# A change to a kernel

A Trainium2 kernel in raw Bass. Each change is traced through the code before it is run; then its result is given, and at the end why.

## The inputs

From the reference program:

~~~python
D_MODEL = 1024
BATCH = 1
SEQ = 1024
DEPTH = 2
DEC_BATCH = 8
DEC_SEQ = 4
PAST_LEN = 8192
PAGE_SIZE = 128
MIX_W = D_MODEL
N_MIXERS = 4
BRANCH_W = MIX_W // N_MIXERS
S5_CH = 16
S5_GROUPS = BRANCH_W // S5_CH
S5_STATE = 64
HGRN_HEADS = 4
HGRN_DK = 64
HGRN_DV = BRANCH_W // HGRN_HEADS
MLSTM_HEADS = 4
MLSTM_DH = BRANCH_W // MLSTM_HEADS
RET_HEADS = 4
RET_DK = 32
RET_DV = BRANCH_W // RET_HEADS
ROPE_BASE = 10000.0
CHUNK = 64
EPS = 1e-6
LOGI_PAD = -1e30
PROJ_SIZES = (
    BRANCH_W, BRANCH_W,
    HGRN_HEADS * HGRN_DK, HGRN_HEADS * HGRN_DK, BRANCH_W, BRANCH_W,
    BRANCH_W, BRANCH_W, BRANCH_W, BRANCH_W, MLSTM_HEADS, MLSTM_HEADS, BRANCH_W,
    RET_HEADS * RET_DK, RET_HEADS * RET_DK, BRANCH_W, BRANCH_W,
)
D_IN = sum(PROJ_SIZES)
kernel_name = 'hymba_style_s5_hgrn2_mlstm_retnet_step'
~~~

The reference program's inputs, by name, type and shape:

~~~text
x_prompt: float32 [1, 1024, 1024]
x_sample: float32 [8, 4, 1024]
state_s5_re: float32 [2, 8, 16, 64]
state_s5_im: float32 [2, 8, 16, 64]
state_hgrn: float32 [2, 8, 4, 64, 64]
state_mlstm_C: float32 [2, 8, 4, 64, 64]
state_mlstm_n: float32 [2, 8, 4, 64]
state_mlstm_m: float32 [2, 8, 4]
state_ret: float32 [2, 8, 4, 32, 64]
norm_w: float32 [2, 1024]
w_in: float32 [2, 1024, 3592]
w_out: float32 [2, 1024, 1024]
final_norm_w: float32 [1024]
s5_lambda_re: float32 [2, 16, 64]
s5_lambda_im: float32 [2, 16, 64]
s5_B_re: float32 [2, 16, 64, 16]
s5_B_im: float32 [2, 16, 64, 16]
s5_C_re: float32 [2, 16, 16, 64]
s5_C_im: float32 [2, 16, 16, 64]
s5_D: float32 [2, 256]
s5_log_dt: float32 [2, 16]
s5_w_glu: float32 [2, 256, 256]
hgrn_lb_logits: float32 [2, 256]
mlstm_b_i: float32 [2, 4]
mlstm_b_f: float32 [2, 4]
~~~

## The kernel

This version passes the check below. Parts that the changes do not touch are left out, as marked.

~~~python
from contextlib import ExitStack
import numpy as np
import concourse.bass as bass
from concourse import mybir
F32 = mybir.dt.float32
F32R = mybir.dt.float32r
U8 = mybir.dt.uint8
ALU = mybir.AluOpType
ACT = mybir.ActivationFunctionType
AX = mybir.AxisListType.X
P = 128
D = 1024
# ... lines 13 to 20 left out
NCH = HALF // CH
# ... lines 22 to 33 left out
BLOCK = {b[0]: b for b in BLOCKS}
# ... lines 35 to 43 left out
    def at(self, key):
        return self.sem, self.value[key]
# ... lines 46 to 53 left out
class Bank:
# ... lines 55 to 57 left out
        self.free = Signal(nc, ctx, name + "_free", uses)
    def claim(self, pe, key):
        i = self.full.keys.index(key)
        if i:
            pe.wait_ge(*self.free.at(self.full.keys[i - 1]))
# ... lines 63 to 87 left out
    at = [i for i, x in enumerate(a) if isinstance(x[1], tuple) and x[1][0] != "take"]
# ... lines 89 to 95 left out
def make_plan(parts):
    passes = range(2 * DEPTH)
    def project(n, br, after=None):
# ... lines 99 to 109 left out
    def mix(n, br):
# ... lines 111 to 113 left out
        if br == "hg":
            out += [((br, n, 0), x) for x in ("A0", "AX", "A1")]
            for c in cs:
# ... lines 117 to 122 left out
                out += [((br, n, c - 1), "D")] * (c > 0)
                out += [((br, n, c), "I")] * (c == NCH)
                out += [((br, n, c), "C")]
# ... lines 126 to 128 left out
            out += [((br, n, cs[-1]), "D")]
            return out
        for c in cs:
            out.append(((br, n, c), "B0"))
            if c:
                out.append(((br, n, c - 1), "D"))
            out += [((br, n, c), "I")] * (c == NCH)
            out += [((br, n, c), "C"), ((br, n, c), "N")]
            out += [((br, n, c), "S")] * (c == NCH)
        return out + [((br, n, cs[-1]), "D")]
    def norm(n):
        out = []
        for t in range(NCH + n % 2):
            ahead = [t + 1] if n == 0 else [NCH] if t == 1 else []
            out += [(("prenorm", n), u) for u in ([0] if n == t == 0 else []) + ahead if u < NCH + n % 2]
            out.append((("norm", n), t))
        return out
    def with_rows(half, n):
        at = (1, 2, 3, 6)
# ... lines 148 to 157 left out
    def s5set(l):
        return [(("s5set", l), x) for x in ("e", "e2", "e3", "b", "va", "vb", "wa", "wb") + SET_PIECES + ("s",)] if "s5" in parts else []
    def s5(n, stages):
        return [(("s5", n), x) for x in stages] if "s5" in parts else []
    def s5_beside(n):
# ... lines 163 to 169 left out
        upto("hg_i", 3 if n % 2 == 0 else 4)
# ... lines 171 to 177 left out
        upto("hg_g", 2)
        return out + s5(n, "z") + todo
    first = norm(0)
    if "s5" in parts:
        first = first[:3] + [(("s5set", 0), "p")] + first[3:] + [(("s5set", 0), "p2"), (("s5set", 0), "p3")]
    head = mix(0, "hg")
    k = head.index((("hg", 0, 0), "B0")) if head else 0
    plan = first + spread(project(0, "hg", {"hg_f": [(("hgpre", 0), None)]}), s5set(0)[:8]) + head[:1] + s5set(0)[8:12] + head[1:k] + s5set(0)[12:]
    head = head[k:]
    filler = []
    for n in passes:
        plan += weave(head, filler + project(n, "ml", {"ml_ifg": [(("mlpre", n), None)]}))
        plan += [(("mlpre", n), "store")] if "ml" in parts else []
        beside = project(n, "rt")
        for t in range(NCH) if n + 1 not in passes and beside else ():
            k = beside.index((("proj", n, "rt_v"), ("mm", (n, "rt_v", t))))
            beside.insert(k + 1, (("final",), t))
        plan += weave(mix(n, "ml"), beside)
        half = project(n, "s5", {"s5_x": s5(n, "u")})
        if n + 1 in passes:
            plan += weave(mix(n, "rt"), with_rows(half, n + 1) + norm(n + 1))
            plan += s5_beside(n)
            head = mix(n + 1, "hg")
            filler, rest = outs(n), s5set(1) if n == 0 else []
            if rest:
                filler = spread(filler[:13], rest[:8]) + filler[13:14] + rest[8:10] + filler[14:15] + rest[10:12] + filler[15:] + rest[12:]
        else:
            done = [(("final",), t) for t in range(2 * NCH + 1)]
            a = [(("last",), (0,) + k) for k in LAST_ORDER]
            m = mix(n, "rt")
            k = m.index((("rt", n, NCH), "I")) if m else 0
            plan += weave(m[:k], half + a[:6])
            plan += s5(n, "w") + a[6:9] + s5(n, ["w2"]) + a[9:12] + s5(n, ["w3"]) + a[12:14] + m[k:k + 1] + s5(n, "y") + a[14:15] + m[k + 1:] + s5(n, "s") + a[15:17]
            plan += s5(n, "g") + a[17:18] + s5(n, "z") + a[18:]
            for t in range(NCH + 1):
# ... lines 213 to 218 stand in the diff
SLEV = [2, 1]
DLEV = [16, 8, 4, 2, 1]
DB = 32
CONST = {}
def constants():
# ... lines 224 to 230 left out
    parts = {
        "ident": np.eye(P),
# ... lines 233 to 243 left out
    at, cols = 0, []
# ... lines 245 to 269 left out
def trunk_kernel(nc, inp, out, parts=("hg", "ml", "rt", "s5")):
    plan = make_plan(parts)
    ctx = ExitStack()
    with ctx:
        def sb(name, shape, dt=F32):
            return ctx.enter_context(nc.sbuf_tensor(name, shape, dt))
# ... lines 276 to 285 left out
        steps = list(dict.fromkeys(s for s, _ in plan))
        norm_tiles = [(s[1], t) for s in steps if s[0] == "norm" for t in tiles_of(s[1])]
# ... lines 288 to 290 left out
        in_blocks = [s[1:] for s in steps if s[0] == "proj"]
        pieces = [part[1] for s, part in plan if s[0] == "proj" and part[0] == "mm"]
        out_pieces = [k for s in steps if s[0] == "out" for k in outs_of(s[1])]
        w_loads, proj_uses = [], []
        for s, part in plan:
            if s[0] == "norm":
                proj_uses += [("norm", s[1], part, g) for g in range(2)]
            elif s[0] == "proj" and part[0] == "mm":
# ... lines 299 to 305 left out
            elif s[0] == "s5set" and part in SET_PIECES:
# ... lines 307 to 316 left out
        mixes = [s for s in steps if s[0] in ("hg", "ml", "rt")]
# ... lines 318 to 327 left out
        for s, part in plan:
# ... lines 329 to 362 left out
        psum = ctx.enter_context(nc.psum_tensor("psum", [P, 8, 512], F32))
        PB = [Bank(nc, ctx, f"proj{i}", [k for k in proj_uses if bank_of[k] == i], psum[:, i, :]) for i in range(3)]
        scores = Bank(nc, ctx, "scores", score_keys, psum[:, 3:5, :])
        outb = Bank(nc, ctx, "outb", mixes, psum[:, 5, :])
        aux = Bank(nc, ctx, "aux", aux_keys, psum[:, 6, :])
        upd = Bank(nc, ctx, "upd", upd_keys, psum[:, 7, :])
        const = sb("const", [P, inp["c_packed"].shape[1]])
        cm = sb("cm", [P, inp["c_masks"].shape[1]], U8)
        def C(name):
            at, rows, width = CONST[name]
            return const[0:rows, at:at + width]
        ident = C("ident")
# ... lines 375 to 426 left out
        R1.at = 0
        hq, hk, hcum = R1.take(2 * W), R1.take(2 * W), R1.take(2 * W)
        hv, hgate = R1.take(5, 256), R1.take(5, 256)
        at = R1.at
        E = R1.take(10, 2 * CH)
        R1.at = at
        hf, hu = R1.take(2 * W), R1.take(2 * W)
        R1.at = 0
        rq, rk = R1.take(4, W), R1.take(W)
        rv, rgate = R1.take(5, 256), R1.take(5, 256)
        at = R1.at
        rtab, rtmp = R1.take(4, W), R1.take(2, HALF)
        R1.at = at
# ... lines 440 to 445 left out
        R2.at = 0
# ... lines 447 to 449 left out
        at = R2.at
        ct = [R2.take(8 * 9 * 16) for _ in range(2)]
        R2.at = at
        cWT = R2.take(8, 2, P)
        cK = cW.rearrange("p r q s c -> p (r q s c)")[0:16, :].rearrange("p (g x) -> p g x", g=16)
        R2.at = 0
        ux, U = R2.take(2, W), R2.take(16, 72)
        sG = R2.take(2, 8, 64)
        at = R2.at
        sX, sE = R2.take(2, 8, 65), R2.take(2, 8, 64)
        R2.at = at
        yT = R2.take(2, W)
        R2.at = at + 8 * 65 * 2 + 1024
        sMx = R2.take(16 * P)
        sWT, sT = sMx.rearrange("p (q r x) -> p q r x", q=8, r=2), sMx.rearrange("p (g x) -> p g x", g=16)
        at = R2.at
        sV = R2.take(2, 8, P)
        R2.at = at
        stmp = [R2.take(8, 64) for _ in range(2)]
        R2.at = at
        yg = R2.take(2, W)
        R2.at = at + 2048
# ... lines 472 to 525 left out
        h_done = signal("h_done", norm_tiles + final_tiles[:NCH])
# ... lines 527 to 566 left out
        y_done = signal("y_done", mixes)
# ... lines 568 to 612 left out
        def before(keys, key, back=1):
# ... lines 614 to 635 left out
        def by_chunk(buf, j, at, ln, rows=slice(0, P)):
# ... lines 637 to 644 left out
        def weight_columns(k):
# ... lines 646 to 648 left out
            _, c0, width, _, _ = BLOCK[k[1]]
            return inp["w_in"][l][:, c0:c0 + width], width
        @block.sync
        def _(sp):
            def load_x(k):
# ... lines 654 to 659 left out
                if prev is not None:
                    if prev in final_tiles:
                        sp.wait_ge(*y_out[tslot[prev]].at(prev))
                    else:
                        sp.wait_ge(*PB[bank_of[("norm",) + prev + (1,)]].full.at(("norm",) + prev + (1,)))
# ... lines 665 to 668 left out
                if mls:
                    sp.wait_ge(*y_done.at(mls[-1]))
# ... lines 671 to 680 left out
            def norm_weights(n):
                src = inp["final_norm_w"] if n == "final" else inp["norm_w"][n // 2]
                sp.dma_start(normw[:, :], src.rearrange("(o d) -> o d", o=1).broadcast_to([P, D])).then_inc(*nw_in.inc(n))
# ... lines 684 to 690 left out
            sp.dma_start(param_rows[0:4, 4, :], inp["s5_D"].rearrange("l (j p) -> (l j) p", p=P)).then_inc(*row_in.inc("D"))
            sp.dma_start(const[:, :], inp["c_packed"]).then_inc(*const_in.inc("packed"))
# ... lines 693 to 704 left out
            for s, part in plan:
# ... lines 706 to 719 left out
                elif s[0] == "s5set" and part == "s":
# ... lines 721 to 726 left out
                    sp.wait_ge(*PB[bank_of[s + ("t3", 0)]].free.at(s + ("t3", 0)))
                    sp.dma_start(WTm[l], cWT.rearrange("p q r x -> p (q r x)")).then_inc(*set_out.inc(s + (2,)))
                    for a in range(2):
                        sp.wait_ge(*PB[bank_of[s + ("k1", a)]].free.at(s + ("k1", a)))
# ... lines 731 to 733 left out
                elif s[0] == "s5" and part == "u":
# ... lines 735 to 738 left out
                    if n % 2 == 0:
                        sp.wait_ge(*set_out.at(("s5set", l, 10)))
                        sp.wait_ge(*set_zero.at(set_zero.keys[-1]))
                    mls = [m for m in mixes if m[0] == "ml" and m[1] == n]
                    if mls:
                        sp.wait_ge(*y_done.at(mls[-1]))
# ... lines 745 to 757 left out
                    if odd:
                        sp.wait_ge(*outb.full.at([m for m in hg_mixes if m[1] == n][-1]))
# ... lines 760 to 788 left out
                elif s[0] == "proj" and part == ("mm", pieces_of_block(*s[1:])[0]):
# ... lines 790 to 799 left out
                    if s[2] == "ml_ifg" and n % 2:
                        if n // 2:
                            sp.wait_ge(*pre_dve.at(("mlpre", n - 2, 0)))
# ... lines 803 to 809 left out
                    if s[2] == "rt_qk":
                        m = [m for m in hg_mixes if m[1] == n]
                        if m:
                            sp.wait_ge(*y_done.at(m[-1]))
                        else:
                            sp.wait_ge(*PB[bank_of[("norm", n, tiles_of(n)[-1], 1)]].full.at(("norm", n, tiles_of(n)[-1], 1)))
# ... lines 816 to 880 left out
                elif s[0] == "final":
                    if part < NCH:
                        kk = ("final", part)
                        sp.wait_ge(*h_done.at(kk))
# ... lines 885 to 903 left out
        def _(pool):
# ... lines 905 to 920 left out
            def power(k):
# ... lines 922 to 926 left out
                nc.gpsimd.tensor_scalar(rstd[:, s:s + 1], ssq[:, s:s + 1], 1.0 / D, EPS, ALU.mult, ALU.add).then_inc(*pool_done.inc())
# ... lines 928 to 937 left out
                    nc.gpsimd.tensor_scalar(rs[0:T, :], mv[0:T, :, 1], EPS if s[0] == "rt" else 4 * EPS, 4.0,
                                            ALU.add, ALU.mult).then_inc(*pool_done.inc())
# ... lines 940 to 945 left out
        def _(act):
# ... lines 947 to 993 left out
            act.wait_ge(*row_in.at("D"))
# ... lines 995 to 999 left out
            nc.scalar.activation(s5d[:, :, :], aux.t[:, 52:56].rearrange("p (l j) -> p l j", l=DEPTH), ACT.Copy).then_inc(*params.inc("D"))
            act.wait_ge(*params.at("D"))
# ... lines 1002 to 1006 left out
            def take_piece(k):
# ... lines 1008 to 1013 left out
                if k == (n, "s5_x", 0, 0):
# ... lines 1015 to 1017 left out
                    if not n:
                        act.wait_ge(*set_out.at(("s5set", 0, 10)))
# ... lines 1020 to 1069 left out
                elif name in ("hg_i", "rt_v"):
                    for src, c in columns(k, 0, 256):
                        nc.scalar.activation((hv if name == "hg_i" else rv)[0:ln, at, c], src, ACT.Copy).then_inc(*(done if c.stop == 256 else act_done.inc()))
            for s, part in plan:
# ... lines 1074 to 1098 left out
                elif s[0] == "s5set" and part == "p2":
# ... lines 1100 to 1105 left out
                    nc.scalar.activation(cs, ph, ACT.Sin, scale=-0.5, bias=C("halfpi")).then_inc(*vec_act.inc("sin"))
                elif s[0] == "s5set" and part == "e":
                    l = s[1]
                    act.wait_ge(*aux.full.at(s + ("C",)))
# ... lines 1110 to 1229 left out
                elif s in hg_evac.value and part == "P":
                    act.wait_ge(*scores.full.at(s + (0,)))
                    if before(mixes, s):
                        act.wait_ge(*outb.full.at(before(mixes, s)))
# ... lines 1234 to 1243 left out
                elif s in mixes and part == "B0":
                    br, n, c = s
                    T = chunk_len(c)
                    turn, tk = aux.t, s + ("turn",)
                    if br == "hg" and 0 < c < NCH:
                        act.wait_ge(*upd.full.at((br, n, c - 1, "U")))
                    elif before(mixes, s):
                        act.wait_ge(*y_done.at(before(mixes, s)))
                    act.wait_ge(*aux.full.at(tk))
                    if br == "ml":
# ... lines 1254 to 1262 left out
                        for h in range(4):
                            nc.scalar.activation(kT[0:T, h * 64:h * 64 + 64], turn[0:T, h * 64:h * 64 + 64], ACT.Copy,
                                                 scale=small[0:T, 12 + h:13 + h]).then_inc(*(aux.free.inc(tk) if h == 3 else act_done.inc()))
# ... lines 1266 to 1269 left out
                    elif br == "hg":
                        nc.scalar.activation(small[0:T, 0:4], turn[0:T, 256:260], ACT.Copy).then_inc(*act_done.inc())
                        nc.scalar.activation(kT[0:T, :], turn[0:T, 0:256], ACT.Copy).then_inc(*aux.free.inc(tk))
                    else:
                        nc.scalar.activation(kT[0:T, 0:128], turn[0:T, 0:128], ACT.Copy).then_inc(*aux.free.inc(tk))
# ... lines 1275 to 1295 left out
        def _(dve):
# ... lines 1297 to 1317 left out
            def scale_rows(k):
# ... lines 1319 to 1329 left out
                nc.vector.scalar_tensor_tensor(v, v, rstd[0:r, sl:sl + 1], normw[0:r, :].rearrange("p (a x) -> p a x", a=2),
                                               ALU.mult, ALU.mult).then_inc(*h_done.inc(k))
# ... lines 1332 to 1378 left out
            for s, part in plan:
# ... lines 1380 to 1394 left out
                elif s[0] == "proj" and part[0] == "mm":
                    n = s[1]
                    if part[1] == pieces_of_block(n, "ml_ifg")[0]:
                        if n:
                            dve.wait_ge(*y_done.at([m for m in mixes if m[1] < n and m[0] == "ml"][-1]))
                        if s5n and n < 2:
                            dve.wait_ge(*set_out.at(("s5set", n, 10)))
                        nc.vector.memset(mq, 0.0).then_inc(*dve_done.inc())
                        nc.vector.memset(mvv[:, :, :, 64:65], 1.0).then_inc(*ml_clear.inc(n))
                    if part[1] == (n, "rt_qk", 0, 0):
                        if n and n % 2 == 0:
                            dve.wait_ge(*ps_out.at([q for q in last_prompt if q[0] == "rt" and q[1] < n][-1] + (0,)))
# ... lines 1407 to 1412 left out
                elif s[0] == "s5set" and part in ("p", "p2", "p3", "e", "e2", "e3", "b", "va", "vb", "wa", "wb"):
# ... lines 1414 to 1435 left out
                    if part == "p":
                        dve.wait_ge(*params.at("D"))
# ... lines 1438 to 1557 left out
                    elif part == "b":
# ... lines 1559 to 1562 left out
                        dve.wait_ge(*aux.free.at(s + ("C",)))
# ... lines 1564 to 1573 left out
                elif s[0] == "s5" and part == "u":
                    n = s[1]
                    if s == s5n[0]:
                        dve.wait_ge(*set_out.at(("s5set", 0, 10)))
# ... lines 1578 to 1692 left out
                elif s[0] == "hgpre":
# ... lines 1694 to 1708 left out
                    for lo, hi, at in ((0, HALF, 0), (HALF, 2 * HALF, 0), (2 * HALF, 2 * W, HALF))[:2 + n % 2]:
                        nc.vector.tensor_tensor_scan(hcum[:, lo:hi], C("reset")[:, at:at + hi - lo], hcum[:, lo:hi], 0.0, ALU.mult, ALU.add).then_inc(*dve_done.inc())
# ... lines 1711 to 1716 left out
                elif s[0] == "mlpre" and part is None:
# ... lines 1718 to 1722 left out
                    if n % 2 == 0:
                        if n:
                            dve.wait_ge(*ps_out.at([q for q in last_prompt if q[0] == "ml" and q[1] < n][-1] + (7,)))
# ... lines 1726 to 1730 left out
                    nc.vector.tensor_tensor_scan(cum, C("reset")[0:4, 0:Wn], lf, 0.0, ALU.mult, ALU.add).then_inc(*dve_done.inc())
# ... lines 1732 to 1769 left out
                elif s in mixes and part == "A1":
# ... lines 1771 to 1791 left out
                    if prev:
                        dve.wait_ge(*outb.full.at(prev))
                    nc.vector.tensor_tensor(decayed_q(c), E[:, 8, 0:2 * T].rearrange("p (o x) -> p o x", o=1).broadcast_to([P, 2, 2 * T]),
                                            q2, ALU.mult).then_inc(*hg_qd.inc(s))
                elif s in hg_mixes and part == "P":
# ... lines 1797 to 1802 left out
                    if c == NCH:
                        dve.wait_ge(*outb.full.at(before(mixes, s)))
# ... lines 1805 to 1822 left out
                elif s in mixes and part == "B0" and s[0] != "hg":
# ... lines 1824 to 1827 left out
                    if prev:
                        dve.wait_ge(*outb.full.at(prev))
# ... lines 1830 to 1846 left out
                elif s in mixes and part in ("I", "S"):
# ... lines 1848 to 1850 left out
                    def expand(h):
                        vs = (v_all[0:TS, c, h * 64:h * 64 + 64] if v_all is not None else mvv[0:TS, c, h, 0:64])
                        nc.vector.tensor_tensor(vexp[h % 2].rearrange("p (b v) -> p b v", b=NB),
                                                vs.rearrange("p (o v) -> p o v", o=1).broadcast_to([TS, NB, 64]),
                                                C("bmask").rearrange("p (b o) -> p b o", o=1).broadcast_to([TS, NB, 64]), ALU.mult).then_inc(*vexp_done.inc(s + (h,)))
# ... lines 1856 to 1877 left out
                    if br == "rt":
                        nc.vector.tensor_scalar(sst[:, 0, :, 0:64], sst[:, 0, :, 0:64], C("gam")[:, 1:2], None, ALU.mult).then_inc(*dve_done.inc())
# ... lines 1880 to 1885 left out
                elif s in mixes and part == "N":
# ... lines 1887 to 1891 left out
                    dv = 65 if br == "ml" else 64
                    v_all = {"hg": hv, "rt": rv}.get(br)
                    dve.wait_ge(*outb.full.at(s))
# ... lines 1895 to 1898 left out
                    if br == "ml":
# ... lines 1900 to 1905 left out
                        nc.vector.tensor_tensor(num, num, outb.t[0:T, 0:260].rearrange("p (h v) -> p h v", h=4), ALU.add).then_inc(*outb.free.inc(s))
                        dve.wait_ge(*outb.free.at(s))
# ... lines 1908 to 1918 left out
                    else:
                        src = outb.t[0:T, 0:256].rearrange("p (h v) -> p h v", h=4)
# ... lines 1921 to 1927 left out
                    for h in range(4):
                        nc.vector.scalar_tensor_tensor(yf[:, h, :], src[:, h, :], mv[0:T, h, 0:1], gate[:, h, :], ALU.subtract, ALU.mult).then_inc(
                            *(outb.free.inc(s) if h == 3 and br != "ml" else dve_done.inc()))
                    if nb == 1:
                        dve.wait_ge(*upd.full.at(s + ("U",)))
                        if br == "rt":
                            nc.vector.tensor_tensor(S_rt[:, :], S_rt[:, :], upd.t[:, 0:64], ALU.add).then_inc(*dve_done.inc())
                            settle()
                            nc.vector.tensor_scalar(S_rt[:, :], S_rt[:, :], C("gam")[:, 0:1], None, ALU.mult).then_inc(*upd.free.inc(s + ("U",)))
# ... lines 1937 to 1944 left out
                    if br != "ml":
                        dve.wait_ge(*outb.free.at(s))
                    dve.wait_ge(*rs_done.at(s))
                    nc.vector.tensor_tensor(yf, yf, rs[0:T, :].rearrange("p (h o) -> p h o", o=1).broadcast_to([T, 4, 64]), ALU.mult).then_inc(*y_done.inc(s))
# ... lines 1949 to 1978 left out
        def _(pe):
            pe.wait_ge(*const_in.at("packed"))
            pe.wait_ge(*dt_rows.at("wide"))
            for k, (rows_, at_) in enumerate(((16, 0), (16, 16), (16, 32), (4, 48), (4, 52))):
                mm = nc.tensor.transpose(aux.t[:, at_:at_ + rows_], param_rows[0:rows_, k, :], ident[0:rows_, 0:rows_])
# ... lines 1984 to 1989 stand in the diff
                        pe.wait_ge(*h_done.at((s[1], t)))
                        for g in range(2):
                            u = ("norm", s[1], t, g)
                            bank = PB[bank_of[u]]
                            bank.claim(pe, u)
                            for k in range(4):
                                mm = nc.tensor.transpose(bank.t[:, k * P:k * P + r], tile_rows((s[1], t))[0:r, g, k * P:(k + 1) * P],
                                                         ident[0:r, 0:r])
                            mm.then_inc(*bank.full.inc(u))
                elif s[0] == "proj" and part[0] in ("mm", "mm2"):
                    b, n = s[1:], s[1]
                    pe.wait_ge(*whi_done.at(b))
                    sl = hslot[b]
                    for k in [part[1]]:
                        bank = PB[bank_of[k]]
                        if part[0] == "mm":
                            bank.claim(pe, k)
                        if part[0] == "mm" and k == [q for q in pieces if q[:2] == b][0]:
                            for t in tiles_of(n):
                                for g in range(2):
                                    u = ("norm", n, t, g)
                                    pe.wait_ge(*PB[bank_of[u]].free.at(u))
                        for kt in range(*((0, 4) if part[0] == "mm" else (4, KT)) if long_piece(k) else (KT,)):
# ... lines 2013 to 2020 left out
                            for x, w in ((hhi, whi), (hhi, wlo), (hlo, whi)):
                                first, last = kt == 0 and w is whi and x is hhi, kt == KT - 1 and x is hlo
                                if BLOCK[b[1]][3] == "ch":
                                    _, c0, ln = piece_psum(k)
# ... lines 2025 to 2033 left out
                elif s[0] == "s5set" and part == "e":
                    k = s + ("C",)
                    aux.claim(pe, k)
                    pe.wait_ge(*set_in.at(s + (7,)))
                    for ri in range(2):
                        for f in range(2):
                            mm = nc.tensor.transpose(aux.t[:, (2 * ri + f) * P:(2 * ri + f + 1) * P], cCn[:, ri, f, :], ident)
                    mm.then_inc(*aux.full.inc(k))
                elif s[0] == "s5set" and part in SET_PIECES:
                    i = int(part[1])
                    banks = [PB[bank_of[s + (part, a)]] for a in range(1 + (part[0] == "k"))]
                    pe.wait_ge(*set_dve.at(s + ("W",)))
                    for a, bank in enumerate(banks):
                        bank.claim(pe, s + (part, a))
                    if part[0] == "t":
                        for q in range(4):
                            mm = nc.tensor.transpose(banks[0].t[:, q * P:(q + 1) * P], cW[:, i // 2, i % 2 * 4 + q].rearrange("p s c -> p (s c)"), ident)
# ... lines 2051 to 2060 left out
                elif s[0] == "s5" and part == "w":
# ... lines 2062 to 2065 left out
                    scores.claim(pe, s + (0,))
# ... lines 2067 to 2072 left out
                    if odd:
                        upd.claim(pe, s + ("w",))
# ... lines 2075 to 2078 left out
                                                          U[:, 8 * a + q, 64:72], start=True, stop=True)
                        pe.wait_ge(*s5_xi.at(s + (1, 1)))
                        for ri in range(2):
                            mm = nc.tensor.transpose(upd.t[:, P + P * ri:2 * P + P * ri], state_rows[:, 0, ri, :], ident)
                        mm.then_inc(*upd.full.inc(s + ("w",)))
                elif s[0] == "s5" and part == "y":
                    odd = s[1] % 2
                    pe.wait_ge(*s5_in["T"].at(s))
                    pe.wait_ge(*s5_in["V"].at(s))
                    pe.wait_ge(*s5_rot.at(s))
                    def both_halves(out, T_cols, b0, X):
                        for q in range(8):
                            for a in range(2):
                                nc.tensor.matmul(out(q, a), U[:, 8 * a + q, b0], sT[:, 8 * a + q, T_cols], start=True, stop=False)
                            for ri in range(2):
                                for a in range(2):
                                    h = slice(64 * a, 64 * a + 64)
                                    v = slice(0, T_cols.stop - T_cols.start)
                                    yield nc.tensor.matmul(out(q, a), X(h, ri, q), sV[h, ri, q, v], start=False, stop=ri == 1)
                    scores.claim(pe, s + (1,))
                    *_, mm = both_halves(lambda q, a: scores.t[64 * a:64 * a + 64, q // 4, q % 4 * P:(q % 4 + 1) * P], slice(0, P), slice(0, 64), lambda h, ri, q: sX[h, ri, q, 0:64])
                    mm.then_inc(*scores.full.inc(s + (1,)))
                    if odd:
                        upd.claim(pe, s + ("y",))
                        *_, mm = both_halves(lambda q, a: upd.t[64 * a:64 * a + NB, q * 64:(q + 1) * 64], slice(64, P), slice(64, 72), lambda h, ri, q: sX0[h, ri, q, :])
                        mm.then_inc(*upd.full.inc(s + ("y",)))
                        aux.claim(pe, s + ("y",))
                        for ri in range(2):
                            nc.tensor.transpose(aux.t[0:8, P * ri:P + P * ri], s5x[:, ri, :], ident)
                            mm = nc.tensor.transpose(aux.t[0:64, 2 * P + P * ri:3 * P + P * ri], sXf[:, ri].rearrange("p b q -> p (b q)"), ident)
                        mm.then_inc(*aux.full.inc(s + ("y",)))
                elif s[0] == "s5" and part == "s":
                    odd = s[1] % 2
                    def turned(out, rows_, nb, steps_):
                        for a in range(2):
                            for t in range(steps_):
                                yield nc.tensor.transpose(out(a, t), rows_[64 * a:64 * a + nb, t * P:(t + 1) * P], ident[64 * a:64 * a + nb, 64 * a:64 * a + nb])
                    pe.wait_ge(*scores.free.at(s + (1,)))
                    scores.claim(pe, s + ("t",))
                    *_, mm = turned(lambda a, t: scores.t[:, a, t * 64:(t + 1) * 64], Yall, 64, 8)
                    mm.then_inc(*scores.full.inc(s + ("t",)))
                    if odd:
                        pe.wait_ge(*upd.free.at(s + ("y",)))
                        aux.claim(pe, s + ("t",))
                        upd.claim(pe, s + ("t",))
                        *m, mm = turned(lambda a, t: (aux, upd)[a].t[:, t * NB:(t + 1) * NB], Ys, NB, DSEQ)
                        m[DSEQ - 1].then_inc(*aux.full.inc(s + ("t",)))
                        mm.then_inc(*upd.full.inc(s + ("t",)))
                elif s[0] == "s5" and part == "z":
                    odd = s[1] % 2
                    pe.wait_ge(*s5_in["G"].at(s))
                    pe.wait_ge(*s5_dve.at(s + ("gelu",)))
                    scores.claim(pe, s + (2,))
                    for j in range(2):
                        for kt in range(2):
                            mm = nc.tensor.matmul(scores.t[:, j, :], wglu[:, kt, j * P:(j + 1) * P], yg[:, kt, 0:HALF], start=kt == 0, stop=kt == 1)
                    mm.then_inc(*scores.full.inc(s + (2,)))
                    if odd:
                        upd.claim(pe, s + ("glu",))
                        for j in range(2):
                            for kt in range(2):
                                mm = nc.tensor.matmul(upd.t[:, j * TS:(j + 1) * TS], wglu[:, kt, j * P:(j + 1) * P], yg[:, kt, HALF:W], start=kt == 0, stop=kt == 1)
                        mm.then_inc(*upd.full.inc(s + ("glu",)))
                elif s[0] == "mlpre" and part is None:
                    n = s[1]
                    scores.claim(pe, s + (0,))
                    for k in [k for k in pieces if k[:2] == (n, "ml_ifg")]:
                        pe.wait_ge(*PB[bank_of[k]].free.at(k))
                    for t in range(NCH):
                        for i in range(2):
                            mm = nc.tensor.transpose(scores.t[0:4, i, t * P:(t + 1) * P], ifc[:, t, 4 * i:4 * i + 4], ident)
                    mm.then_inc(*scores.full.inc(s + (0,)))
                    if n % 2:
                        upd.claim(pe, s + ("s",))
                        for i in range(2):
                            mm = nc.tensor.transpose(upd.t[0:4, TS * i:TS * i + TS], ifc[0:TS, NCH, 4 * i:4 * i + 4], ident[0:TS, 0:TS])
                        mm.then_inc(*upd.full.inc(s + ("s",)))
                elif s in mixes and part in ("B0", "I", "C", "S"):
# ... lines 2157 to 2160 left out
                    dv = 65 if br == "ml" else 64
                    def v(h):
                        if br == "ml":
                            return mvv[0:T, c, h, :]
                        return (hv if br == "hg" else rv)[0:T, c, h * 64:h * 64 + 64]
                    def q(h):
                        if br == "hg":
                            return decayed_q(c)[:, h % 2, h // 2 * T:h // 2 * T + T]
                        return (rq if br == "rt" else mq)[:, h, cc]
                    def state(h, b=None):
                        j = 0 if br == "rt" else h // 2
                        if b is not None:
                            return sst[:, j, b, 0:dv]
                        return S_rt[:, :] if br == "rt" else (S_hg if br == "hg" else S_ml)[:, j, :]
                    def score_bank(j):
                        scores.claim(pe, s + (j,))
# ... lines 2177 to 2190 left out
                        elif br == "rt":
                            mm = nc.tensor.matmul(scores.t[0:T, 0, 0:4 * T].rearrange("p (h t) -> p h t", h=4), rk[:, cc], rq[:, :, cc], start=True, stop=True)
                        else:
                            for i in range(2):
                                nc.tensor.matmul(scores.t[0:T, 0, i * 2 * T:(i + 1) * 2 * T].rearrange("p (h t) -> p h t", h=2),
                                                 mk[:, i, cc], mq[:, 2 * i:2 * i + 2, cc], start=True, stop=True)
                            for h in range(4):
                                mm = nc.tensor.matmul(scores.t[0:T, 1, h * T:(h + 1) * T], ident[0:4, h:h + 1].broadcast_to([4, T]),
                                                      rows[:, A_, cc], start=True, stop=True)
                        mm.then_inc(*scores.full.inc(s + (j,)))
                    tk = s + ("turn",)
                    if part == "B0":
                        if br == "hg":
                            pe.wait_ge(*hg_prod.at(s))
                        elif br == "rt":
                            pe.wait_ge(*rot_done.at(n))
                        else:
                            pe.wait_ge(*pre_dve.at(("mlpre", n, 0)))
                        if c in (0, NCH):
                            for k in [k for k in pieces if k[0] == n and k[1] in ("hg_i", "rt_v", "ml_v", "ml_k", "ml_q") and k[1][:2] == br]:
                                pe.wait_ge(*PB[bank_of[k]].free.at(k))
                        aux.claim(pe, tk)
                        if br == "rt":
                            mm = nc.tensor.transpose(aux.t[0:T, 0:P], rk[:, cc], ident)
                        else:
                            for j in range(2):
                                src = E[:, 7, j * T:j * T + T] if br == "hg" else mk[:, j, cc]
                                mm = nc.tensor.transpose(aux.t[0:T, j * P:(j + 1) * P], src, ident)
                        if br == "hg":
                            for j in range(2):
                                mm = nc.tensor.matmul(aux.t[0:T, 256 + 2 * j:258 + 2 * j], E[:, 9, j * T:j * T + T], C("headsel"), start=True, stop=True)
                        if br == "ml":
                            for i, slot in enumerate((G_, SP_, M_, WK_)):
                                nc.tensor.transpose(aux.t[0:T, 256 + 4 * i:260 + 4 * i], rows[:, slot, cc], ident[0:4, 0:4])
                            nb = NB if sample else 1
                            for j in range(2):
                                lhs = C("selj")[:, j * P:(j + 1) * P]
                                last = rows[:, SP_, HALF + DSEQ - 1:W:DSEQ] if sample else rows[:, SP_, cc.stop - 1:cc.stop]
                                mm = nc.tensor.matmul(aux.t[:, 272 + nb * j:272 + nb * (j + 1)], lhs, last, start=True, stop=True)
                        mm.then_inc(*aux.full.inc(tk))
                        score_bank(0)
                        continue
                    if part == "I":
                        ik = s + ("inter",)
                        upd.claim(pe, ik)
                        pe.wait_ge(*ss_in.at(s + (ss_parts[br] - 1,)))
                        for h in range(4):
                            for b in range(NB):
                                mm = nc.tensor.matmul(upd.t[0:dv, h * TS + DSEQ * b:h * TS + DSEQ * (b + 1)], state(h, b),
                                                      q(h)[:, DSEQ * b:DSEQ * (b + 1)], start=True, stop=True)
                        mm.then_inc(*upd.full.inc(ik))
                        continue
                    if part == "S":
                        sk = s + ("su",)
                        scores.claim(pe, sk)
                        dk = 32 if br == "rt" else 64
                        for h in range(4):
                            p0 = 32 * h if br == "rt" else h % 2 * 64
                            pe.wait_ge(*vexp_done.at(s + (h,)))
                            mm = nc.tensor.matmul(scores.t[p0:p0 + dk, 0 if br == "rt" else h // 2, :], kT[0:T, h * dk:(h + 1) * dk], vexp[h % 2],
                                                  start=True, stop=True)
                            if h != 2:
                                mm.then_inc(*(vexp_used.inc(s + (h,)) if h < 2 else scores.full.inc(sk)))
                        continue
                    if sample:
                        pe.wait_ge(*upd.free.at(s + ("inter",)))
                    elif before(upd_keys, s + ("U",)):
                        pe.wait_ge(*upd.free.at(before(upd_keys, s + ("U",))))
                    if br == "hg":
                        pe.wait_ge(*hg_qd.at(s))
                        pe.wait_ge(*(hg_st if c < NCH else hg_pred).at(s))
                    else:
                        pe.wait_ge(*st_done.at(s))
                    outb.claim(pe, s)
                    for h in range(4):
                        o = outb.t[0:T, h * dv:(h + 1) * dv]
                        if br != "ml":
                            if sample:
                                nc.tensor.matmul(o, oT[0:dv, h, :], ident[0:dv, 0:dv], start=True, stop=False)
                            else:
                                nc.tensor.matmul(o, q(h), state(h), start=True, stop=False)
                        mm = nc.tensor.matmul(o, stt[0:T, h, 0:T], v(h), start=br == "ml", stop=True)
                    mm.then_inc(*outb.full.inc(s))
                    if br == "ml":
                        ak = s + (1,)
                        scores.claim(pe, ak)
                        for h in range(4):
                            o = scores.t[0:T, 0, h * dv:(h + 1) * dv]
                            if sample:
                                mm = nc.tensor.matmul(o, oT[0:dv, h, :], ident[0:dv, 0:dv], start=True, stop=True)
# ... lines 2281 to 2283 left out
                    pe.wait_ge(*aux.free.at(tk))
                    dk = 32 if br == "rt" else 64
                    if not sample:
                        uk = s + ("U",)
                        upd.claim(pe, uk)
                        for h in range(4):
                            p0 = 32 * h if br == "rt" else h % 2 * 64
                            c0 = 0 if br == "rt" else h // 2 * dv
                            mm = nc.tensor.matmul(upd.t[p0:p0 + dk, c0:c0 + dv], kT[0:T, h * dk:(h + 1) * dk], v(h), start=True, stop=True)
                        mm.then_inc(*upd.full.inc(uk))
                    else:
                        if br == "ml":
                            nk = s + ("n",)
                            upd.claim(pe, nk)
                            for h in range(4):
                                p0 = h % 2 * 64
                                mm = nc.tensor.matmul(upd.t[p0:p0 + 64, h // 2 * NB:(h // 2 + 1) * NB], kT[0:T, h * 64:h * 64 + 64], C("bmask"), start=True, stop=True)
                            mm.then_inc(*upd.full.inc(nk))
                elif s in mixes and part == "D":
                    br, n, c = s
                    T = chunk_len(c)
                    pe.wait_ge(*y_done.at(s))
                    xk = s + ("mixed",)
                    aux.claim(pe, xk)
                    for j in range(2):
                        mm = nc.tensor.transpose(aux.t[:, j * P:j * P + T], y[0:T, 2 * j:2 * j + 2, :], ident[0:T, 0:T])
                    mm.then_inc(*aux.full.inc(xk))
                elif s[0] == "last":
                    h, b, t = part
                    if part == (0,) + LAST_ORDER[0]:
                        pe.wait_ge(*aux.free.at([k for k in aux_keys if k[0] == "ml" and k[-1] == "mixed"][-1]))
                    if part == (1, 0, 0):
                        pe.wait_ge(*s5_dve.at(("s5", LAST, "mixed")))
                        pe.wait_ge(*aux.free.at([k for k in aux_keys if k[0] == "rt" and k[-1] == "mixed"][-1]))
# ... lines 2318 to 2320 left out
                    bank.claim(pe, s + part)
# ... lines 2322 to 2329 left out
                elif s[0] == "out":
                    n, k = s[1], part
                    if k == outs_of(n)[0]:
                        if s5n:
                            pe.wait_ge(*s5_dve.at(("s5", n, "mixed")))
                        done = [k for k in aux_keys if k[0] not in ("s5set", "params") and k[1] <= n]
# ... lines 2336 to 2341 left out
                    bank.claim(pe, k)
# ... lines 2343 to 2352 left out
OUTPUTS = {
    "y_prompt": (1, SEQ, D), "y_sample": (NB, DSEQ, D),
# ... lines 2355 to 2361 left out
def kernel(**inputs):
# ... lines 2363 to 2368 left out
    inp = {k: nc.dram_tensor("in_" + k, a.shape, mybir.dt.from_np(a.dtype), kind="ExternalInput").ap() for k, a in arrays.items()}
# ... lines 2370 to 2373 left out
~~~

## The check

Each version is built for the chip and then run in the instruction-level simulator with its race detector on. The run must end, and the outputs must be finite and agree with the reference within bounds. A version can fail by a data race, a semaphore race, a deadlock, NaN or inf, wrong values, a read of memory that it has not written, or a refusal by the build. The simulator fills memory that was never written with NaN and refuses most reads of bytes that still belong to an earlier tile.

## Change 1, to the kernel above

~~~diff
--- before.py
+++ after.py
@@ -213,6 +213,16 @@
                 plan += [(("last",), (1, b, t)) for b in range(4)] + done[NCH + t:NCH + t + 1]
     return plan
 SET_PIECES = ("t0", "t1", "t2", "t3", "k0", "k1")
+SPARE = {
+    (("norm", 0), 0): 5, (("norm", 0), 2): 15, (("norm", 0), 3): 7,
+    (("proj", 0, "hg_i"), ("mm", (0, "hg_i", 3))): 26, (("proj", 0, "hg_g"), ("mm", (0, "hg_g", 2))): 9,
+    (("s5set", 0), "k1"): 12, (("mlpre", 0), None): 17, (("hg", 0, 2), "C"): 11, (("ml", 0, 3), "D"): 3,
+    (("proj", 1, "hg_g"), ("mm", (1, "hg_g", 2))): 4, (("hg", 1, 0), "B0"): 9, (("hg", 1, 2), "B0"): 5, (("s5set", 1), "t3"): 14,
+    (("proj", 1, "ml_ifg"), ("mm", (1, "ml_ifg", 2))): 13, (("ml", 1, 1), "D"): 9, (("ml", 1, 3), "D"): 8, (("s5", 1), "y"): 4,
+    (("out", 1), (1, 0, 3)): 4, (("proj", 2, "ml_ifg"), ("mm", (2, "ml_ifg", 2))): 4, (("hg", 2, 3), "B0"): 9, (("ml", 2, 3), "D"): 3,
+    (("proj", 3, "hg_g"), ("mm", (3, "hg_g", 2))): 4, (("hg", 3, 0), "B0"): 3, (("ml", 3, 1), "D"): 8, (("ml", 3, 2), "D"): 5,
+    (("ml", 3, 3), "D"): 12, (("rt", 3, NCH), "I"): 4, (("s5", 3), "z"): 12,
+}
 LAST_ORDER = [(b, t) for b in (0, 1) for t in range(3)] + [(b, t) for b in (0, 1) for t in (3, 4)] + [(b, t) for b in (2, 3) for t in range(NCH + 1)]
 LEVELS = [64, 32, 16, 8, 4, 2, 1]
 NL = len(LEVELS)
@@ -1984,6 +1994,8 @@
             mm.then_inc(*aux.full.inc(("params", -1)))
             pe.wait_ge(*pool_setup.at("all"))
             for s, part in plan:
+                for _ in range(SPARE.get((s, part), 0)):
+                    nc.tensor.matmul(outb.t[:, 272:512], ident, const[:, 0:240], start=True, stop=True)
                 if s[0] == "norm":
                     for t in [part]:
                         r = chunk_len(t)
~~~

### Trace

1. Hunk 1 adds the dict `SPARE`, keyed by plan entries `(s, part)` with counts from 3 to 26; it touches no buffer. Hunk 2 makes TensorE issue that many matmuls `outb.t[:, 272:512] = ident.T @ const[:, 0:240]`, `start=True, stop=True`, ahead of each such entry. They write PSUM bank 5 (`psum[:, 5, :]`) on all 128 partitions, read `const`, and carry no wait, no `outb.claim` and no increment.

2. Is `NCH` defined for the key `("rt", 3, NCH)`? `NCH = HALF // CH` stands at line 21, above the dict. `SEQ` 1024 in two halves and `range(NCH + 1)` over tiles 0 to 4 in `LAST_ORDER` give NCH = 4. A plan entry absent from `SPARE` yields 0 through `.get`.

3. Are the operands legal? lhsT `ident` is [128, 128] fp32 in SBUF, and rhs `const[:, 0:240]` is [128, 240] fp32. The output is 240 fp32 columns, bytes 1088 to 2048 of one bank, inside the 512-column limit. `ident` is the first part and takes 128 columns; further constants such as `selj` (256 wide) make `const` wider than 240. `sp.dma_start(const[:, :], inp["c_packed"])` writes every byte, and `pe.wait_ge(*const_in.at("packed"))` precedes the loop, so the read is of written data.

4. Do the bytes overlap live data? The mixes write `outb.t[0:T, h * dv:(h + 1) * dv]`, at most 4 × 65 = 260 columns, and VectorE reads `0:260` or `0:256`. Columns 272 to 511 are disjoint from these, and no printed line reads them.

5. Can `start=True` break an accumulation? The Trainium skill, "PSUM — Partial Sum Buffer", states that such a matmul clears the written-bits of the whole bank on its quadrants. The groups in `outb` (`start=True, stop=False`, then `start=br == "ml", stop=True`) open and close within one part "C". The spare matmuls fall only between plan entries, so no group is open. Cleared bits leave the data intact, which closes this suspicion.

6. Is bank 5 in use by another engine at that moment? The same page states that two engines on one bank and quadrant collide even on disjoint columns, and that the guard belongs on the bank. The reader is VectorE part "N": `dve.wait_ge(*outb.full.at(s))`, then reads up to `outb.free.inc(s)`. A TensorE write is ordered after those reads only by `outb.claim`, by `y_done.at(s)` in part "D", or by a wait implying them. The spares run before the entry's own waits.

7. Early keys. `("norm", 0)` tiles 0, 2, 3, the `hg_i` and `hg_g` pieces of pass 0, and `(("s5set", 0), "k1")` lie before the first "C". No reader of `outb` exists yet, so they are clean.

8. The "ml" order, c = 0 to 3 for an even pass: B0(0), C(0), N(0), B0(1), D(0), C(1), N(1), B0(2), D(1), C(2), N(2), B0(3), D(2), C(3), N(3), D(3). Take `(("ml", 0, 3), "D"): 3`. Pass 0 is even and has no sample chunk, so D(3) is the closing `cs[-1]` entry. TensorE in C(3) does `mm.then_inc(*outb.full.inc(s))`, then the `scores` and `upd` matmuls. Its waits there are `scores.claim` on the earlier key `s + (0,)`, `aux.free.at(tk)` and `upd.claim`, all met by work before N(3). N has no TensorE branch, so the next mix entry on TensorE is D(3), whose three spares come before `pe.wait_ge(*y_done.at(s))`.

9. Meanwhile VectorE runs `tensor_tensor(num, num, outb.t[0:T, 0:260]..., ALU.add).then_inc(*outb.free.inc(s))` after `outb.full`. The spares write all four quadrants of bank 5 and no printed wait puts them after `outb.free`. Could woven projection pieces order them? Their `bank.claim` waits on `PB[...].free`, incremented in the printed lines by ScalarE in `take_piece`; none of those lines waits on N(3). The bodies of `weave` and much of `take_piece` are left out.

10. The middle keys `(("ml", 1, 1), "D")` and `(("ml", 3, 2), "D")` come after B0(c+1). There TensorE waits on `pre_dve`, `aux.claim` and `scores.claim`, which for c+1 waits on the free of `s + (1,)` of chunk c. The line that frees it is left out, so these stay undecided.

11. `(("hg", 0, 2), "C"): 11` places spares before `outb.claim(pe, s)` and before the `upd.free` wait. D(1) stands ahead of C(2) in the printed order and waits on `y_done` of chunk 1, which follows `outb.free`; that closes this key. `(("hg", 1, 2), "B0")` and `(("hg", 2, 3), "B0")` precede their own waits, and their position against N of the earlier chunk is in lines left out. `(("ml", 2, 3), "D")` repeats step 8 exactly.

12. Remaining risks. No semaphore count changes and no wait is added, so neither deadlock nor semaphore race arises. No space grows and no output value depends on the spare columns.

13. Weighing. Values, legality and counts hold. The fault left is an unordered TensorE write to bank 5 beside the VectorE read in N, plainest at `("ml", 0, 3)` and `("ml", 2, 3)` "D", on disjoint columns but the same bank and quadrants. A pass would need an ordering from unprinted lines at these keys. The forecast is a PSUM bank conflict reported as a data race.

Verdict before the run: it fails with a data race (chance of passing: 30 in 100).

### Result

The version failed with a data race.

~~~text
PsumBankConflict: PSUM bank conflict (core 0): PE WRITE(psum) and the earlier DVE READ(psum) both use PSUM bank 5, partitions 0-31, and nothing orders them: the earlier instruction is DVE instruction #511 and engine PE is only synchronized with DVE instructions through #508.
Prior Instruction I-4537 : DVE TensorTensor wait:S[scores_free]>=13 out=[dt.float32@ex_set:[[512, 128], [1, 260]]] in=[dt.float32@ex_set:[[512, 128], [1, 260]], dt.float32@psum_set+2560:[[4096, 128], [1, 260]]] op=AluOpType.add  update:S[outb_free]++1
Current Instruction I-10101 :  PE Matmult out=[dt.float32@psum_set+2832:[[4096, 128], [1, 240]]] in=[dt.float32@const_set:[[1293, 128], [1, 240]], dt.float32@const_set:[[1293, 128], [1, 128]]] start_tensor_calc=True stop_tensor_calc=True tile_size=(128, 128) tile_position=(0, 0) 
~~~

## Trying a fix

Step 9 found this fault. The PE write at 2832 = 2560 + 272 is a spare; DVE #511 reads 260 columns from 2560 in part "N", likely for `("ml", 0, 3)`. PE is synchronized only through #508, so every spare needs `outb.free` of the latest "C" first.

~~~diff
--- before.py
+++ after.py
@@ -1994,7 +1994,15 @@
             mm.then_inc(*aux.full.inc(("params", -1)))
             pe.wait_ge(*pool_setup.at("all"))
+            owed, latest = 0, None
             for s, part in plan:
-                for _ in range(SPARE.get((s, part), 0)):
-                    nc.tensor.matmul(outb.t[:, 272:512], ident, const[:, 0:240], start=True, stop=True)
+                owed += SPARE.get((s, part), 0)
+                if owed and (latest is None or latest[1] == "N"):
+                    if latest is not None:
+                        pe.wait_ge(*outb.free.at(latest[0]))
+                    for _ in range(owed):
+                        nc.tensor.matmul(outb.t[:, 272:512], ident, const[:, 0:240], start=True, stop=True)
+                    owed = 0
+                if s in mixes and part in ("C", "N"):
+                    latest = s, part
                 if s[0] == "norm":
                     for t in [part]:
~~~

Every spare now follows the last VectorE read of bank 5, and the next read follows a later `outb.full`. Spares that would fall between "C" and "N" are held until "N" has passed in the plan, so TensorE waits only for VectorE work that precedes it there. The later `outb.free` increments follow the counted ones on VectorE. The remaining risk is a deadlock through a left-out wait that runs against plan order, which looks small. Chance of passing: 88 in 100.

The patched version passed the check.

The run confirms that waiting on `outb.free` orders the spares behind the bank 5 reads; the patched version was not run on a chip. It cures the fault and keeps all the counts. "every spare needs `outb.free`" is too wide: the keys of step 7 precede any "C", and the patch issues them without a wait. The spares can no longer run beside the bank 5 reads of part "N". For the "D" keys, a place behind `y_done.at(s)` would also serve.

## Why change 1 failed

The deciding rule is in the Trainium skill, "PSUM — Partial Sum Buffer", and the message agrees with it: two engines on one bank and quadrant collide even on disjoint columns. A chip is harmed when the two accesses overlap in time, with `PSUM_COLLISION`, status 1004 and mostly wrong data read (not run). Before the change TensorE wrote `outb` only after `outb.claim(pe, s)`, which waits until the earlier chunk's reader has freed the bank.

The trace in hindsight. Steps 6, 8 and 9 hold and decided the forecast. Step 9 rested on the left-out bodies of `weave` and `take_piece`; the result shows that nothing ordered the reported pair. Step 2 inferred NCH = 4 without `HALF` or `CH` printed. The open keys of steps 10 and 11 are not settled by the failing run, which reports one conflict. The patched version needs no answer for them, because it issues spares either before the first "C" or after a wait on the latest `outb.free`.

To carry over. When filler matmuls are added into unused columns of a PSUM bank, check at each insertion point that the writes are ordered, by a direct wait or through other waits, after the last access of another engine to that bank and quadrant and before the next one. Disjoint columns in the same bank and quadrant give no protection.
